# A change to a kernel

A Trainium2 kernel in raw Bass. Each change is traced through the code before it is run; then its result is given, and at the end why.

## The inputs

From the reference program:

~~~python
D_MODEL = 1024
BATCH = 1
SEQ = 256
DEPTH = 2
D_MIX = 1024
M_HEADS = 4
M_HEAD_DIM = 96
M_WIDTH = M_HEADS * M_HEAD_DIM
M_CHUNK = 128
CONV_WIDTH = 4
A_HEADS = 6
A_NOPE = 64
A_ROPE = 32
A_QK_DIM = A_NOPE + A_ROPE
A_V_DIM = 64
A_WIDTH = A_HEADS * A_V_DIM
A_Q_RANK = 256
A_KV_RANK = 128
ROPE_THETA = 10000.0
Q_BLOCK = 128
C_GROUPS = 4
C_GROUP_DIM = 64
C_WIDTH = C_GROUPS * C_GROUP_DIM
C_CHUNK = 128
IN_SIZES = (M_WIDTH, M_WIDTH, M_WIDTH, M_WIDTH, M_HEADS, M_HEADS,
            A_Q_RANK, A_KV_RANK, A_ROPE, C_WIDTH, C_WIDTH)
D_IN = 4 * M_WIDTH + 2 * M_HEADS + A_Q_RANK + A_KV_RANK + A_ROPE + 2 * C_WIDTH
N_GROUPS = 4
EXPERTS_PER_GROUP = 8
N_EXPERTS = N_GROUPS * EXPERTS_PER_GROUP
TOP_K = 2
D_EXPERT = 256
MOE_BLOCK = 256
EPS = 1e-6
DEPTH_2 = 1
HEAD_DIM = 64
N_HEADS_MOBA = 8
N_HEADS_SB = 8
WIDTH_MOBA = N_HEADS_MOBA * HEAD_DIM
WIDTH_SB = N_HEADS_SB * HEAD_DIM
MOBA_BLOCK = 256
MOBA_TOPK = 3
MOBA_Q_CHUNK = 16
SB_Q_BLOCK = 128
REL_BUCKETS = 32
def setup_inputs(seed=0):
    out = dict(first_inputs(seed))
    for name, value in second_inputs(seed + 1).items():
        if name != "x":
            out[name + "_2"] = value
    return out
def setup_inputs(seed=0):
    import zlib
    import numpy as np
    out = dict(_drawn_inputs(seed))
    spreads = {}
    factors = {'m_conv_b': 3.403,
     'a_q_norm': 4.251,
     'a_q_head_norm': 4.554,
     'a_k_head_norm': 3.703,
     'c_v_norm': 8.0,
     'mix_out_norm': 3.014,
     'ffn_norm': 2.776,
     'b_group': 7.808,
     'b_expert': 4.423,
     'norm_w_2': 8.0,
     'merge_gate_b_2': 41.656,
     'q_norm_w_2': 8.0,
     'k_norm_w_2': 8.0,
     'rel_bias_2': 5.98}
    for name, (base, spread) in spreads.items():
        noise = np.random.default_rng([zlib.crc32(name.encode()), seed]).standard_normal(out[name].shape)
        drawn = base * np.exp(spread * noise) if base else spread * noise
        out[name] = jnp.asarray(drawn.astype(out[name].dtype))
    for name, factor in factors.items():
        out[name] = (out[name] * factor).astype(out[name].dtype)
    return out
~~~

## The kernel

This version passes the check below. Parts that the changes do not touch are left out, as marked.

~~~python
from contextlib import ExitStack
import concourse.bass as bass
import numpy as np
from concourse import mybir
F32 = mybir.dt.float32
BF16 = mybir.dt.bfloat16
I32 = mybir.dt.int32
ALU = mybir.AluOpType
ACT = mybir.ActivationFunctionType
AX = mybir.AxisListType
P = 128
SEQ = 256
NT = SEQ // P
# ... lines 14 to 19 left out
NE = N_GROUPS * PER_GROUP
DE = 256
CELL = 64
PAIRS = NE // 2
ARENA = 19200
CELLS_OVER = 8
# ... lines 26 to 39 left out
HALF = 512
# ... lines 41 to 51 left out
    before = {0: [0], 1: [1], 2: [3], 3: [5], 4: [7], 5: [8], 6: [9], 7: [10], 8: [11]}[h]
    after = {1: [2], 2: [4], 3: [6]}.get(h, [])
# ... lines 54 to 112 left out
class Chain:
    def __init__(self, eng, sem, base=0):
        self.eng, self.sem, self.n = eng, sem, base
    def note(self, ins):
        self.n = self.n + 1
        ins.then_inc(self.sem, 1)
    def __call__(self, ins):
        self.note(ins)
        self.eng.wait_ge(self.sem, self.n)
def program(nc, io, out, mixer=True, second=True):
    with ExitStack() as ctx:
        def sb(name, shape, dt=F32):
            return ctx.enter_context(nc.sbuf_tensor(name, shape, dt))
        def sem(name):
            return ctx.enter_context(nc.semaphore(name))
        bank = [ctx.enter_context(nc.psum_tensor(f"bank{b}", [P, HALF], F32)) for b in range(8)]
# ... lines 129 to 137 left out
        late = ctx.enter_context(nc.sbuf_tensor("arena", [P, ARENA], F32))
# ... lines 139 to 160 left out
        def nxt(*shape):
            n = 1
            for w in shape:
                n *= w
            at[0] += n
            return place(at[0] - n, *shape)
        logits = nxt(NT, N_GROUPS + NE)
        groupwork = nxt(NT, 3, N_GROUPS)
        scores = nxt(NT, NE)
        work = nxt(NT, NE)
        pick = nxt(NT, 2, NE)
        rowmax = nxt(NT)
        expin = nxt(NT, 8)
        expout = nxt(NT, 8)
        gates = nxt(2, NT)
        slot_of = nxt(2, NT)
        position = nxt(NT + 1, NE)
        over = nxt(3, NE)
        overlist = nxt(CELLS_OVER, NE)
# ... lines 180 to 201 stand in the diff
        conv_raw = place(0, 2 * M_HEADS, 3 + SEQ)
        prob = place(0, 2, 3 * P)
        probT = place(6 * P, 2, 3 * P)
        at[0] = 2 * M_HEADS * (3 + SEQ)
        turned_at = at[0]
        conv_out = nxt(2 * M_HEADS, SEQ)
        decay = nxt(NT, M_HEADS, P)
        qkT = place(turned_at, 2 * A_HEADS, SEQ)
        gate_raw = place(turned_at + 2 * M_HEADS * SEQ, C_GROUPS, P)
        proj_a = nxt(NT, A_COLS)
        b_at = at[0]
        proj_b = nxt(NT, B_COLS)
        kv = place(b_at, NT, A_HEADS, NOPE + V_DIM)
        qk = nxt(NT, 2 * A_HEADS, QK_DIM)
        diag_at = at[0]
        qk_square = nxt(2 * A_HEADS, QK_DIM)
# ... lines 218 to 342 left out
        def full(eng, plan, name):
            b, n = plan[name]
            eng.wait_ge(filled[b], n)
            return bank[b]
# ... lines 347 to 361 left out
        xf_ready = sem("xf_ready")
        xf_turned = sem("xf_turned")
        xfT_ready = sem("xfT_ready")
        logits_done = sem("logits_done")
        exp_wanted = sem("exp_wanted")
        exp_done = sem("exp_done")
        picked = sem("picked")
        rest_ready = sem("rest_ready")
        parts_ready = sem("parts_ready")
        counted = sem("counted")
        over_ready = sem("over_ready")
        acc_done = sem("acc_done")
        slots_ready = sem("slots_ready")
        gates_ready = sem("gates_ready")
        rows_made = sem("rows_made")
# ... lines 377 to 383 stand in the diff
        extra = [pair_sems(f"over{l}") for l in range(DEPTH)]
        extra_slots = [sem(f"over{l}_slots_ready") for l in range(DEPTH)]
        extra_rows_made = [sem(f"over{l}_rows_made") for l in range(DEPTH)]
        extra_rows = [sem(f"over{l}_rows_ready") for l in range(DEPTH)]
        extra_landed = [[sem(f"over{l}_landed{par}") for par in range(2)] for l in range(DEPTH)]
        extra_freed = [[sem(f"over{l}_freed{par}") for par in range(2)] for l in range(DEPTH)]
        UP_LO, UP_HI, DOWN = (2, 5), (3, 0), (4, 1)
        of_pair = [1, 1, 0, 0, 0, 1]
        over_land = [[extra_landed[l][par] for par in of_pair] for l in range(DEPTH)]
        over_wait = [[extra_freed[l][par] for par in of_pair] for l in range(DEPTH)]
        over_free = [{s: extra_freed[l][of_pair[s]] if s in DOWN else None for s in range(RING)}
                     for l in range(DEPTH)]
        OVER_BYTES = 160
        START_BANKS = (4, 7, 6, 4)
        mixer_uses = [2 if s < 2 else 1 for s in range(RING)] if mixer else [0] * RING
        layer_uses = [b + PAIRS // 2 for b in mixer_uses]
        pair_bytes = [32 if s in DOWN else 64 for s in range(RING)]
        layer_lands = [16 * b + PAIRS // 2 * n for b, n in zip(mixer_uses, pair_bytes)]
# ... lines 402 to 409 left out
        def _(sp):
            for t in range(NT):
                sp.dma_start(x[:, t, :], io["x"][0, t * P:(t + 1) * P, :]).then_inc(loaded_x[t], 16)
            def load_pair(l, par, experts, lands, frees, used):
                for h, s in ((0, UP_LO[par]), (1, UP_HI[par])):
                    sp.wait_ge(frees[s], used(s))
                    for w, name in ((0, "w1"), (1, "w3")):
# ... lines 417 to 441 left out
            for l in range(DEPTH):
                if mixer:
# ... lines 444 to 454 left out
                    for s in range(2):
                        sp.wait_ge(freed[s], l * layer_uses[s] + 2)
                        sp.dma_start(unit_view(s, HALF), io["w_out"][l, :, s * HALF:(s + 1) * HALF].rearrange(
                            "(k p) n -> p k n", p=P)).then_inc(landed[s], 16)
                with sp.Fori(0, PAIRS // 2) as j:
# ... lines 460 to 463 left out
                n_over = sp.value_load(overint[0:1, l, CELLS_OVER:CELLS_OVER + 1], min_val=0, max_val=2)
                with sp.If(n_over > 0):
                    for s in range(RING):
                        sp.wait_ge(freed[s], (l + 1) * layer_uses[s] + 1)
                    with sp.Fori(0, n_over) as j:
# ... lines 469 to 473 left out
                with sp.Else():
                    sp.nop()
            if second:
# ... lines 477 to 482 left out
                def columns(name):
                    c = COLUMNS.index(name) * HALF
                    unit(name, io["w_in_2"][0, :, c:c + HALF])
# ... lines 486 to 503 left out
                for name in SECOND_UNITS[RING:]:
# ... lines 505 to 510 left out
                    else:
                        n = int(name[-1])
                        unit(name, io["w_out_2"][0, :, n * HALF:(n + 1) * HALF])
# ... lines 514 to 519 left out
        def _(pool):
# ... lines 521 to 537 left out
            for l in range(DEPTH):
# ... lines 539 to 563 left out
                                head_rstd_ready)
                if l:
                    pool.wait_ge(over_ready, l)
                pool.dma_start(w_router[:, :, 0:N_GROUPS], io["w_group"][l].rearrange("(p k) g -> p k g", p=P))\
                    .then_inc(loaded_ffn, 16)
                pool.dma_start(w_router[:, :, N_GROUPS:], io["w_expert"][l].rearrange("(p k) g -> p k g", p=P))\
                    .then_inc(loaded_ffn, 16)
                pool.dma_start(router_bias[:, 0:N_GROUPS], io["b_group"][l:l + 1, :].broadcast_to([P, N_GROUPS]))\
                    .then_inc(loaded_ffn, 16)
                pool.dma_start(router_bias[:, N_GROUPS:], io["b_expert"][l:l + 1, :].broadcast_to([P, NE]))\
                    .then_inc(loaded_ffn, 16)
                if mixer:
                    pool.wait_ge(y_rows, NT * (l + 1))
                elif l:
                    pool.wait_ge(xf_ready, NT * l)
                else:
# ... lines 580 to 587 stand in the diff
            if second:
                pool.wait_ge(xf_ready, NT * PER * DEPTH)
                load_gain("norm_w_2", 0)
                norm(PER * DEPTH)
                pool.wait_ge(s_sums_ready, 1)
                rstd_of(s_rstd, s_sums, S_DIM, s_rstd_ready)
        @block.tensor
        def _(pe):
            def gather(quarter, it, S, dst, release=None):
                pe.wait_ge(S["hot_ready"], it + 1)
                for k in range(2):
                    for t in range(NT):
                        for i in range(3):
                            ins = pe.matmul(dst[:, 2 * k * P:2 * (k + 1) * P], xf_parts[i][:, t, 2 * quarter + k, :],
                                            onehot[:, t, :], start=(t == 0 and i == 0), stop=(t == NT - 1 and i == 2))
                            if release is not None and k == 0 and t == 0 and i == 0:
                                ins.then_inc(release, 1)
# ... lines 605 to 615 stand in the diff
                        at = i * SEQ + t * P
                        ins = pe.matmul(dst[:, at:at + P], columns[:, i, t:t + 1].broadcast_to([P, P]), ident,
                                        start=True, stop=True)
                return ins
            def expert_pair(par, it, q, S, land, free, lands):
                pe.wait_ge(S["y_ready"], 2 * q + 1)
                for h, s in ((0, UP_LO[par]), (1, UP_HI[par])):
                    pe.wait_ge(land[s], lands(s))
                    view = up_view(s)
                    for k in range(4):
                        if par == 0 and k % 2 == 0:
                            pe.wait_ge(S["xg_ready"], 4 * it + (2 * h + k // 2 + 1))
                        for e in range(2):
                            at = P * par + CELL * e
                            ins = pe.matmul(bank[5][CELL * e:CELL * (e + 1), :], xg[:, 4 * h + k, at:at + CELL],
                                            view[:, e, :, k, :],
                                            start=(h == 0 and k == 0), stop=(h == 1 and k == 3))
                            if par == 1 and h == 0 and k == 0 and e == 0:
                                ins.then_inc(free[DOWN[0]], 1)
                            if h == 1 and k == 0 and e == 0 and free[UP_LO[par]] is not None:
                                ins.then_inc(free[UP_LO[par]], 1)
                ins.then_inc(S["up_done"], 1)
# ... lines 638 to 644 stand in the diff
                    ins = pe.transpose(bank[7][:, c * P:(c + 1) * P],
                                       hidden[:, par, :].rearrange("p (f c) -> p c f", c=2)[:, c, :], ident)
                ins.then_inc(S["turn_done"], 1)
# ... lines 648 to 654 stand in the diff
                    gather(2, it + 1, S, bank[4])
                s = DOWN[par]
                pe.wait_ge(land[s], lands(s))
                pe.wait_ge(S["turned_ready"], q + 1)
                for n in range(2):
                    for c in range(2):
                        for e in range(2):
                            ins = pe.matmul(bank[5 + n][CELL * e:CELL * (e + 1), :],
                                            turned[:, par, c, CELL * e:CELL * (e + 1)],
                                            down_view(s)[:, e, c, n * HALF:(n + 1) * HALF],
                                            start=(c == 0), stop=(c == 1))
                    ins.then_inc(S["down_done"], 1)
                if par == 1:
                    pe.wait_ge(S["xg_ready"], 4 * it + 7)
                    gather(3, it + 1, S, bank[4], free[s])
            zeros = const["zeros"].bitcast(BF16)
            def zero_acc(first):
                for b in range(4):
                    ins = pe.matmul(bank[b][:, :], zeros[:, 0:P], zeros, start=first, stop=not first,
                                    skip_group_check=True)
                return ins
            pe.wait_ge(loaded_consts, 16)
            for s in range(RING):
                pe.nop().then_inc(freed[s], 1)
            def turn(m):
                for t in range(NT):
                    pe.wait_ge(xf_ready, NT * m + t + 1)
                    for half in range(2):
# ... lines 683 to 685 left out
                        for i in range(4):
                            ins = pe.transpose(bank[4 + u % 2][:, i * P:(i + 1) * P], xf[:, t, 4 * half + i, :], ident)
                        ins.then_inc(xf_turned, 1)
                pe.wait_ge(xfT_ready, 4 * m + 4)
            def mix(l):
                plan = plans[l]
                hd = slice(0, M_DIM)
                def open_bank(name):
# ... lines 694 to 696 left out
                    return bank[b]
# ... lines 698 to 701 left out
                def token_unit(u, t, release=None):
# ... lines 703 to 706 left out
                    for k in range(KD):
                        ins = pe.matmul(dst[:, 0:w], xfT[:, k, t * P:(t + 1) * P], unit_view(u, w)[:, k, :],
                                        start=(k == 0), stop=(k == KD - 1))
                        if release is not None and k == 0:
                            ins.then_inc(freed[release], 1)
                    done(ins, name)
                def head_unit(u, i, name, release=None):
                    dst = open_bank(name)
                    lands(u, 1)
                    for h in range(2):
                        for k in range(KD):
# ... lines 718 to 720 left out
                            if release is not None and h == 0 and k == 0:
                                ins.then_inc(freed[release], 1)
# ... lines 723 to 888 left out
                for n in range(2):
                    lands(n, 2)
                    for t in range(NT):
                        name = f"out{2 * t + n}"
                        dst = open_bank(name)
                        for k in range(KD):
                            ins = pe.matmul(dst[:, :], xfT[:, k, t * P:(t + 1) * P], unit_view(n, HALF)[:, k, :],
# ... lines 896 to 899 left out
            for l in range(DEPTH):
# ... lines 901 to 905 left out
                for t in range(NT):
                    for k in range(KD):
                        ins = pe.matmul(bank[6][:, t * 36:(t + 1) * 36], xfT[:, k, t * P:(t + 1) * P],
# ... lines 909 to 916 left out
                pe.matmul(bank[7][:, 0:NE], const["before"], work[:, 0, :], start=True, stop=True)
                pe.matmul(bank[7][:, NE:2 * NE], const["before"], work[:, 1, :], start=True, stop=False)
                pe.matmul(bank[7][:, NE:2 * NE], ones, work[:, 0, :], start=False, stop=True)
                pe.matmul(bank[7][:, 2 * NE:3 * NE], ones, work[:, 0, :], start=True, stop=False)
                pe.matmul(bank[7][:, 2 * NE:3 * NE], ones, work[:, 1, :], start=False, stop=True)\
                    .then_inc(counted, 1)
                pe.wait_ge(slots_ready, l + 1)
                spread_rows(bank[5], slot_of).then_inc(rows_made, 1)
                pe.wait_ge(parts_ready, l + 1)
                it0 = l * (PAIRS // 2 + 1)
                for quarter, b in enumerate(START_BANKS):
                    if quarter == 3:
                        pe.wait_ge(main["xg_ready"], 4 * it0 + 1)
                    gather(quarter, it0, main, bank[b])
                pe.wait_ge(gates_ready, l + 1)
                pe.wait_ge(main["xg_ready"], 4 * it0 + 3)
                spread_rows(bank[6], gates).then_inc(rows_made, 1)
                pe.wait_ge(rows_ready, 2 * l + 1)
                with pe.Fori(0, PAIRS // 2) as j:
                    for par in range(2):
                        expert_pair(par, j + it0, 2 * j + (l * PAIRS + par), main, landed, freed,
# ... lines 938 to 944 stand in the diff
                with pe.If(n_over > 0):
                    S = extra[l]
                    for par in range(2):
                        pe.nop().then_inc(extra_freed[l][par], 1)
                    pe.nop().then_inc(S["gathered"], 4)
                    pe.wait_ge(extra_slots[l], 1)
                    spread_rows(bank[5], slot_of).then_inc(extra_rows_made[l], 1)
                    pe.wait_ge(extra_rows[l], 1)
                    with pe.Fori(0, n_over) as j:
# ... lines 954 to 960 stand in the diff
                    combine(1, n)
                zero_acc(False).then_inc(acc_done, 1)
            def last_block():
                plan = plan2
                def open_bank(name):
                    b, n = plan[name]
                    pe.wait_ge(drained[b], n - 1)
                    return bank[b]
                def done(ins, name):
                    ins.then_inc(filled[plan[name][0]], 1)
                def unit(name, cols):
                    s, n = unit2[name]
                    pe.wait_ge(landed[s], DEPTH * layer_lands[s] + 16 * n)
                    return ring[s][:, :].rearrange("p (k n) -> p k n", n=cols)
                behind = []
# ... lines 976 to 978 left out
                def token_tile(u, t):
                    dst = open_bank(f"{u}{t}")
                    w = unit(u, HALF)
# ... lines 982 to 989 left out
                def pair_unit(u):
                    w = unit(u, HALF)
# ... lines 992 to 1027 left out
                def first_stage(h):
# ... lines 1029 to 1031 left out
                    pe.matmul(dst[:, 0:SEQ], k[:, 0:P], q, start=True, stop=False, skip_group_check=True)
                    done(pe.matmul(dst[:, SEQ:3 * P], k[:, P:], q[:, P:], start=False, stop=False,
                                   skip_group_check=True), f"z{h}")
# ... lines 1035 to 1038 left out
                def second_stage(h):
# ... lines 1040 to 1042 left out
                    pe.matmul(dst[:, 0:SEQ], const["fromon"], log[:, 0:SEQ], start=False, stop=False,
                              skip_group_check=True)
                    pe.matmul(dst[:, P:SEQ], ones, log[:, SEQ:], start=False, stop=False, skip_group_check=True)
                    done(pe.matmul(dst[:, SEQ:3 * P], const["fromon"], log[:, SEQ:], start=False, stop=True,
                                   skip_group_check=True), f"r{h}")
# ... lines 1048 to 1085 left out
                for t in range(NT):
                    for n in range(2):
                        for a, u in enumerate(("upa", "upb")):
# ... lines 1089 to 1091 left out
                            for k in range(4):
                                ins = pe.matmul(dst[:, :], s_oT[:, a, k, t * P:(t + 1) * P],
                                                w[:, k, n * HALF:(n + 1) * HALF], start=(k == 0), stop=(k == 3))
# ... lines 1095 to 1103 left out
                for n in range(2):
                    w = unit(f"out{n}", HALF)
# ... lines 1106 to 1110 left out
                        done(ins, f"out{2 * t + n}")
            if second:
                turn(PER * DEPTH)
                last_block()
        @block.scalar
        def _(act):
            step = Chain(act, act_step)
            def copy_quarter(quarter, it, S, src):
                act.wait_ge(S["gathered"], 4 * it + (quarter + 1))
                act.activation(xg[:, 2 * quarter:2 * quarter + 2, :], src[:, :].rearrange("p (k s) -> p k s", k=2),
                               ACT.Copy).then_inc(S["xg_ready"], 1)
            def expert_pair(par, it, q, S):
                act.wait_ge(S["up_done"], q + 1)
                act.activation(silu[:, par, :], bank[5][:, 0:DE], ACT.Silu).then_inc(S["silu_ready"], 1)
                if par == 1:
                    for quarter in range(3):
# ... lines 1127 to 1133 stand in the diff
                for t in range(NT):
                    if m == 0:
                        act.wait_ge(loaded_x[t], 16)
                    else:
                        act.wait_ge(x_tile_ready if t == 0 else x_ready, m)
                    if m or t:
                        act.wait_ge(squares, NT * m + t)
                    act.activation(square, x[:, t, :], ACT.Square, accum_out=stats[:, t:t + 1])\
                       .then_inc(squares, 1)
                for u in range(4 * m, 4 * m + 4):
                    act.wait_ge(xf_turned, u + 1)
                    t, half = u % 4 // 2, u % 2
                    act.activation(xfT[:, 4 * half:4 * half + 4, t * P:(t + 1) * P],
                                   bank[4 + u % 2][:, :].rearrange("p (k s) -> p k s", k=4), ACT.Copy)\
                       .then_inc(xfT_ready, 1)
            def mix(l):
                plan = plans[l]
                hd = slice(0, M_DIM)
                def copy_out(name, dst, src):
                    src_bank = full(act, plan, name)
                    act.activation(dst, src(src_bank), ACT.Copy).then_inc(left(plan, name), 1)
                def token_unit(u, t):
                    c0, c1 = UNIT_COLS[u][0] - A_COLS, UNIT_COLS[u][1] - A_COLS
                    src = full(act, plan, f"u{u}t{t}")
                    if c0 < A_COLS < c1:
                        w = A_COLS - c0
                        step(act.activation(proj_a[:, t, c0:], src[:, 0:w], ACT.Copy))
                        ins = act.activation(proj_b[:, t, 0:c1 - A_COLS], src[:, w:c1 - c0], ACT.Copy)
                    elif c0 < A_COLS:
                        ins = act.activation(proj_a[:, t, c0:c1], src[:, 0:c1 - c0], ACT.Copy)
                    else:
                        ins = act.activation(proj_b[:, t, c0 - A_COLS:c1 - A_COLS], src[:, 0:c1 - c0], ACT.Copy)
                    ins.then_inc(left(plan, f"u{u}t{t}"), 1)
                def heads(name, first):
                    copy_out(name, conv_raw[hd, first:first + 2, 3:],
# ... lines 1169 to 1235 left out
            for l in range(DEPTH):
# ... lines 1237 to 1245 left out
                it0 = l * (PAIRS // 2 + 1)
                act.wait_ge(rows_made, 2 * l + 1)
                act.activation(slot_rows, bank[5][:, :].rearrange("p (i s) -> p i s", i=2), ACT.Copy)\
                   .then_inc(rows_ready, 1)
                for quarter, b in enumerate(START_BANKS):
                    copy_quarter(quarter, it0, main, bank[b])
                act.wait_ge(rows_made, 2 * l + 2)
                act.activation(gate_rows, bank[6][:, :].rearrange("p (i s) -> p i s", i=2), ACT.Copy)\
                   .then_inc(rows_ready, 1)
                with act.Fori(0, PAIRS // 2) as j:
                    for par in range(2):
                        expert_pair(par, j + it0, 2 * j + (l * PAIRS + par), main)
                act.wait_ge(over_ready, l + 1)
                n_over = act.value_load(overint[0:1, l, CELLS_OVER:CELLS_OVER + 1], min_val=0, max_val=2)
                with act.If(n_over > 0):
                    S = extra[l]
                    act.nop().then_inc(S["xg_ready"], 4)
                    act.wait_ge(extra_rows_made[l], 1)
                    act.activation(slot_rows, bank[5][:, :].rearrange("p (i s) -> p i s", i=2), ACT.Copy)\
                       .then_inc(extra_rows[l], 1)
                    with act.Fori(0, n_over) as j:
                        for par in range(2):
                            expert_pair(par, j, 2 * j + par, S)
                with act.Else():
                    act.nop()
            def last_block():
                plan = plan2
                def copy_out(name, dst, src, scale=1.0):
                    src_bank = full(act, plan, name)
                    act.activation(dst, src(src_bank), ACT.Copy, scale=scale).then_inc(left(plan, name), 1)
# ... lines 1276 to 1324 left out
                    if h == 4:
                        copied(act, plan, "za0", "za1", "zb0", "zb1")
                        act.activation(s_z, s_z, ACT.Silu).then_inc(s_silu_ready, 1)
                for i in range(4):
                    a, t = i // 2, i % 2
                    copy_out(f"oT{i}", s_oT[:, a, :, t * P:(t + 1) * P],
                             lambda b: b[:, :].rearrange("p (k s) -> p k s", k=4))
                act.wait_ge(s_gates_in, 1)
                act.activation(s_gates, s_gates, ACT.Sigmoid).then_inc(s_gate_ready, 1)
                for u in range(4):
                    t, half = u // 2, u % 2
                    copy_out(f"yT{u}", xfT[:, 4 * half:4 * half + 4, t * P:(t + 1) * P],
                             lambda b: b[:, :].rearrange("p (k s) -> p k s", k=4))
            if second:
                norm_turn(PER * DEPTH)
                last_block()
# ... lines 1341 to 1348 stand in the diff
                for t in range(NT):
                    link(dve.tensor_scalar(hotwork[:, :], slots_gathered[:, :], slot_of[:, 0, t:t + 1], None,
                                           ALU.is_equal))
                    ins = dve.scalar_tensor_tensor(onehot[:, t, :], slots_gathered[:, :], slot_of[:, 1, t:t + 1],
                                                   hotwork[:, :], ALU.is_equal, ALU.add)
                    if t < NT - 1:
                        link(ins)
                ins.then_inc(S["hot_ready"], 1)
# ... lines 1357 to 1384 stand in the diff
                    dve.wait_ge(S["gathered"], 4 * it + 4)
# ... lines 1386 to 1398 stand in the diff
                rev = const["rev"][:, 0:n].unsqueeze(1).broadcast_to([P, NT, n])
                link(dve.tensor_reduce(m, src, AX.X, ALU.max))
                link(dve.tensor_tensor(dst, src, mb, ALU.is_equal))
                link(dve.tensor_tensor(dst, dst, rev, ALU.mult))
                link(dve.tensor_reduce(m, dst, AX.X, ALU.max))
                link(dve.tensor_tensor(dst, dst, mb, ALU.is_equal))
            def route(l):
                gl, el = logits[:, :, 0:N_GROUPS], logits[:, :, N_GROUPS:]
                bias = router_bias[:, :].unsqueeze(1).broadcast_to([P, NT, 36])
                gw = [groupwork[:, :, i, :] for i in range(3)]
                rb = lambda n: rowmax[:, :].unsqueeze(2).broadcast_to([P, NT, n])
                dve.wait_ge(logits_done, l + 1)
                step(dve.tensor_copy(logits[:, :, :], bank[6][:, 0:72].rearrange("p (t n) -> p t n", t=NT)))
                step(dve.tensor_tensor(gw[0], gl, bias[:, :, 0:N_GROUPS], ALU.add))
                first_of(gw[1], gw[0], N_GROUPS, step)
                step(dve.tensor_scalar(gw[2], gw[1], -1.0, -NEG, ALU.add, ALU.mult))
# ... lines 1415 to 1423 left out
                step(dve.tensor_reduce(rowmax[:, :], gl, AX.X, ALU.max))
                step(dve.tensor_tensor(expin[:, :, 0:N_GROUPS], gl, rb(N_GROUPS), ALU.subtract))
                step(dve.tensor_tensor(gw[2], expin[:, :, 0:N_GROUPS], gw[1], ALU.mult))
                step(dve.tensor_reduce(expin[:, :, 4:5], gw[2], AX.X, ALU.add))
                step(dve.tensor_reduce(rowmax[:, :], scores[:, :, :], AX.X, ALU.max))
                for i in range(2):
                    step(dve.tensor_tensor(scores[:, :, :], pick[:, :, i, :], el, ALU.mult))
                    step(dve.tensor_reduce(expin[:, :, 5 + i:6 + i], scores[:, :, :], AX.X, ALU.add))
                dve.tensor_tensor(expin[:, :, 5:7], expin[:, :, 5:7], rb(2), ALU.subtract).then_inc(exp_wanted, 1)
                dve.wait_ge(counted, l + 1)
                step(dve.tensor_copy(position[:, :, :], bank[7][:, 0:3 * NE].rearrange("p (t e) -> p t e", e=NE)))
# ... lines 1435 to 1439 left out
                dve.nop().then_inc(slots_ready, 1)
            def find_slots():
                for i in range(2):
                    step(dve.tensor_tensor(scores[:, :, :], pick[:, :, i, :], biased, ALU.mult))
                    step(dve.tensor_reduce(slot_of[:, i, :], scores[:, :, :], AX.X, ALU.add))
            def finish_route(l):
                dve.wait_ge(exp_done, l + 1)
                step(dve.tensor_reduce(expin[:, :, 0:1], expout[:, :, 0:N_GROUPS], AX.X, ALU.add))
# ... lines 1448 to 1454 left out
            def overflow(l):
# ... lines 1456 to 1470 left out
                step(dve.tensor_reduce(oversum[:, 0:CELLS_OVER], overlist[:, :, :], AX.X, ALU.add))
# ... lines 1472 to 1477 left out
                step(dve.tensor_tensor(b, total, cells, ALU.subtract))
                step(dve.tensor_scalar(b, b, float(CELL), float(CELL * (NE - 1)), ALU.mult, ALU.add))
                step(dve.tensor_tensor(b, b, const["cell64"], ALU.subtract))
# ... lines 1481 to 1517 left out
            def mix(l):
# ... lines 1519 to 1543 left out
                dve.scalar_tensor_tensor(log_f, z[:, :, 4:8], 0.0, gate_in[:, :, 2, 4:8], ALU.min, ALU.subtract)\
# ... lines 1545 to 1556 left out
                def causal_max(name, t):
# ... lines 1558 to 1562 left out
                    step(dve.tensor_reduce(run_max[:, t, :], masked, AX.X, ALU.max))
                def decays(t):
# ... lines 1565 to 1569 left out
                    dve.tensor_tensor(decay[:, t, :, :], spread(const["causal_t"].unsqueeze(1), M_HEADS, P), src,
                                      ALU.subtract).then_inc(left(plan, name), 1)
# ... lines 1572 to 1591 left out
                step(dve.tensor_tensor(rel, z[:, :, 0:4], cum[:, :, 0, :], ALU.subtract))
# ... lines 1593 to 1603 left out
                dve.tensor_reduce(head_sums[:, 4:12].rearrange("p (t g) -> p t g", t=NT),
                                  v_square.rearrange("p t (g d) -> p t g d", g=C_GROUPS), AX.X, ALU.add)\
# ... lines 1606 to 1617 left out
                step(dve.tensor_tensor(small_exp[:, 0, :], carry, run_max[:, 1, :], ALU.subtract))
# ... lines 1619 to 1634 left out
                for t in range(NT):
# ... lines 1636 to 1638 left out
                    ins = dve.tensor_reduce(head_sums[:, 12 + 12 * t:24 + 12 * t], qk_square, AX.X, ALU.add)
# ... lines 1640 to 1646 left out
                for t in range(NT):
# ... lines 1648 to 1652 left out
                    dve.nop().then_inc(pt_ready, 1)
# ... lines 1654 to 1658 left out
                dve.nop().then_inc(kw_ready, 1)
# ... lines 1660 to 1664 left out
                for t in range(NT):
# ... lines 1666 to 1680 left out
                    step(dve.tensor_tensor(a, w[0], w[1], ALU.subtract))
# ... lines 1682 to 1710 left out
                for h in range(A_HEADS):
# ... lines 1712 to 1717 left out
                    step(dve.tensor_reduce(soft[:, h, 0, 0:1], prob[:, h % 2, 0:P], AX.X, ALU.max))
                    step(dve.tensor_reduce(soft[:, h, 0, 1:2], prob[:, h % 2, P:], AX.X, ALU.max))
# ... lines 1720 to 1723 left out
                    elif h == 1:
                        step(dve.tensor_reduce(head_sums[:, 0:8].rearrange("p (t h) -> p t h", t=NT),
                                               m_square.rearrange("p t (h d) -> p t h d", h=M_HEADS), AX.X, ALU.add))
                        step(dve.tensor_tensor(c_square, out_c, out_c, ALU.mult))
                    elif h == 2:
                        dve.tensor_reduce(head_sums[:, 8:16].rearrange("p (t h) -> p t h", t=NT),
                                          c_square.rearrange("p t (h d) -> p t h d", h=C_GROUPS), AX.X, ALU.add)\
# ... lines 1731 to 1757 left out
                for t in range(NT):
                    a = rows[:, t, M_WIDTH:M_WIDTH + A_WIDTH]
                    step(dve.tensor_tensor(a_square, a, a, ALU.mult))
                    dve.tensor_reduce(head_sums[:, 16 + 6 * t:22 + 6 * t],
                                      a_square.rearrange("p (h d) -> p h d", d=V_DIM), AX.X, ALU.add)\
                       .then_inc(head_sums_ready, 1)
                    dve.wait_ge(head_sums_ready, 5 * l + 4 + t)
                for t in range(NT):
                    rstds(5 + t)
                    a = rows[:, t, M_WIDTH:M_WIDTH + A_WIDTH]
                    h = a.rearrange("p (h d) -> p h d", d=V_DIM)
                    step(dve.tensor_tensor(h, h, spread(head_rstd[:, 16 + 6 * t:22 + 6 * t].unsqueeze(2), A_HEADS,
                                                        V_DIM), ALU.mult))
                    dve.tensor_tensor(a, a, gain[:, M_WIDTH:M_WIDTH + A_WIDTH], ALU.mult).then_inc(y_rows, 1)
                for n in range(2):
                    for t in range(NT):
                        name = f"out{2 * t + n}"
                        src = full(dve, plan, name)
                        xs = x[:, t, n * HALF:(n + 1) * HALF]
                        dve.tensor_tensor(xs, xs, src[:, :], ALU.add).then_inc(left(plan, name), 1)
                        copied(dve, plan, name)
                        if (t, n) == (0, 1):
                            dve.nop().then_inc(x_tile_ready, 1)
# ... lines 1781 to 1787 stand in the diff
                if mixer:
                    norm(PER * l, "p (k i) -> p k i", 3 * l + 1)
                    if l == 0:
                        rope_tables()
                    mix(l)
                norm(PER * (l + 1) - 1, "p (i k) -> p k i", 3 * (l + 1) if mixer else l + 1)
                dve.wait_ge(xf_ready, NT * PER * (l + 1))
                step(dve.tensor_copy(xf_parts[0], xf[:, :, :, :]))
                dve.tensor_tensor(xf_rest, xf[:, :, :, :], xf_parts[0], ALU.subtract).then_inc(rest_ready, 1)
                dve.wait_ge(loaded_ffn, ROUTER_LOADS * (l + 1))
                route(l)
                it0 = l * (PAIRS // 2 + 1)
                link = Chain(dve, main["vec"], l * LAYER_LINKS)
                for i in range(2):
                    step(dve.tensor_scalar(slots_gathered[:, i * P:(i + 1) * P], const["iota"], float(i * P), None,
                                           ALU.add))
                plain_hot(it0, main, link)
                finish_route(l)
                dve.nop().then_inc(gates_ready, 1)
                step(dve.tensor_copy(lane_slot, const["lane"]))
                dve.wait_ge(rows_ready, 2 * l + 1)
                overflow(l)
                dve.wait_ge(rows_ready, 2 * l + 2)
                with dve.Fori(0, PAIRS // 2) as j:
                    for par in range(2):
                        expert_pair(par, j + it0, 2 * j + (l * PAIRS + par), main,
                                    LOOP_LINKS * j + (l * LAYER_LINKS + PLAIN_LINKS + par * (PLAIN_LINKS + PAIR_LINKS)))
                n_over = dve.value_load(overint[0:1, l, CELLS_OVER:CELLS_OVER + 1], min_val=0, max_val=2)
                with dve.If(n_over > 0):
                    S = extra[l]
                    dve.nop().then_inc(S["hot_ready"], 1)
# ... lines 1819 to 1825 stand in the diff
                            expert_pair(par, j, 2 * j + par, S,
                                        LOOP_LINKS * j + par * (PLAIN_LINKS + PAIR_LINKS))
                with dve.Else():
                    dve.nop()
                dve.wait_ge(acc_done, l + 1)
                for t in range(NT):
                    for n in range(2):
                        xs = x[:, t, n * HALF:(n + 1) * HALF]
                        ins = dve.tensor_tensor(xs, xs, bank[2 * t + n][:, :], ALU.add)
                        if (t, n) != (NT - 1, 1):
                            step(ins)
                    if t == 0:
                        dve.nop().then_inc(x_tile_ready, 1)
                ins.then_inc(x_ready, 1)
            def last_block():
                plan = plan2
# ... lines 1842 to 1845 left out
                for t in range(NT):
                    copied(dve, plan, f"qa{t}", f"ka{t}")
                    step(dve.tensor_tensor(s_square, s_qk[:, t, :], s_qk[:, t, :], ALU.mult))
                    ins = dve.tensor_reduce(s_sums[:, n * t:n * (t + 1)],
                                            s_square.rearrange("p (h d) -> p h d", h=n), AX.X, ALU.add)
# ... lines 1851 to 1860 left out
                dve.nop().then_inc(f_ready, 1)
# ... lines 1862 to 1870 left out
                dve.nop().then_inc(s_qk_ready, 1)
                def merge_tile(name):
# ... lines 1873 to 1875 left out
                    at = "ab".index(name[1]) * D + int(name[2]) * HALF
                    src = full(dve, plan, name)
                    dve.tensor_tensor(s_gates[:, t, at:at + HALF], src[:, :],
                                      xf[:, :, :, :].rearrange("p t k i -> p (t k i)")[:, at:at + HALF], ALU.add)\
# ... lines 1880 to 1883 left out
                for h in range(S_HEADS + 1):
                    front, back = step_tiles(h)
                    if h < S_HEADS:
# ... lines 1887 to 1895 left out
                        step(dve.tensor_reduce(s_soft[:, h, 0, 0:1], p[:, 0:P], AX.X, ALU.max))
                        step(dve.tensor_reduce(s_soft[:, h, 0, 1:2], p[:, P:], AX.X, ALU.max))
# ... lines 1898 to 1932 left out
                dve.nop().then_inc(s_gates_in, 1)
# ... lines 1934 to 1939 left out
                for t in range(NT):
                    for n in range(2):
                        at = n * HALF
                        dst = rows[:, t, at:at + HALF]
                        src = full(dve, plan, f"ya{t}{n}")
                        dve.tensor_tensor(dst, s_gates[:, t, at:at + HALF], src[:, :], ALU.mult)\
                           .then_inc(left(plan, f"ya{t}{n}"), 1)
                        src = full(dve, plan, f"yb{t}{n}")
                        g = s_gates[:, t, D + at:D + at + HALF]
# ... lines 1949 to 1954 left out
                for n in range(2):
                    for t in range(NT):
                        name = f"out{2 * t + n}"
                        src = full(dve, plan, name)
                        xs = x[:, t, n * HALF:(n + 1) * HALF]
                        dve.tensor_tensor(xs, xs, src[:, :], ALU.add).then_inc(left(plan, name), 1)
                        copied(dve, plan, name)
                        if (t, n) == (0, 1):
                            dve.nop().then_inc(x_tile_ready, 1)
                dve.nop().then_inc(x_ready, 1)
# ... lines 1965 to 1967 left out
_INS = ["x", "positions", "attn_norm", "w_in", "m_conv_w", "m_conv_b", "m_gate_bias", "a_q_norm", "a_kv_norm",
        "a_w_uq", "a_w_ukv", "a_q_head_norm", "a_k_head_norm", "c_v_norm", "c_w_s", "c_b_s", "mix_out_norm",
        "w_out", "ffn_norm", "w_group", "b_group", "w_expert", "b_expert", "w1", "w3", "w2",
# ... lines 1971 to 1986 left out
~~~

## The check

Each version is built for the chip and then run in the instruction-level simulator with its race detector on. The run must end, and the outputs must be finite and agree with the reference within bounds. A version can fail by a data race, a semaphore race, a deadlock, NaN or inf, wrong values, a read of memory that it has not written, or a refusal by the build. The simulator fills memory that was never written with NaN and refuses most reads of bytes that still belong to an earlier tile.

## Change 1, to the kernel above

~~~diff
--- before.py
+++ after.py
@@ -180,22 +180,17 @@
         oversum = nxt(CELLS_OVER + 1)
         slots_gathered = nxt(2 * P)
         onehot = nxt(NT * P).bitcast(BF16).rearrange("p (t s) -> p t s", t=NT)
-        onehot_words = nxt(2, SEQ // 2)
-        onehotT = onehot_words.rearrange("p a s -> p (a s)").bitcast(BF16).rearrange("p (a s) -> p a s", a=2)
+        onehotT = nxt(2, SEQ)
         hotwork = nxt(2 * P)
-        tokens_hot = nxt(3, SEQ)
+        tokens_hot = nxt(2, SEQ)
         slot_rows = nxt(2, SEQ)
         gate_rows = nxt(2, SEQ)
         lane_slot = nxt(1)
-        slot_gate = nxt(3)
         xg = nxt(KD, 2 * P)
         silu = nxt(2, DE)
         hidden = nxt(2, DE)
         turned = nxt(2, 2, P)
-        y_words = nxt(2, 3 * HALF)
-        y_parts = y_words.rearrange("p a n -> p (a n)").bitcast(BF16)\
-            .rearrange("p (a i n c) -> p a i n c", a=2, i=3, n=2)
-        y_rest = nxt(2, HALF)
+        y = nxt(2, 2, HALF)
         biased = nxt(NT, NE)
         xf_parts = [nxt(NT * D // 2).bitcast(BF16).rearrange("p (t k i) -> p t k i", t=NT, k=KD) for _ in range(3)]
         xf_rest = nxt(NT, KD, P)
@@ -377,7 +372,7 @@
         rows_ready = sem("rows_ready")
         stored = sem("stored")
         PAIR_SEMS = ("hot_ready", "turn_done", "gathered", "xg_ready", "up_done", "silu_ready",
-                     "hidden_ready", "turned_ready", "down_done", "high_ready", "y_ready", "low_ready", "vec")
+                     "hidden_ready", "turned_ready", "down_done", "y_ready", "vec")
         def pair_sems(tag):
             return {n: sem(f"{tag}_{n}") for n in PAIR_SEMS}
         main = pair_sems("main")
@@ -580,8 +575,8 @@
                     pool.wait_ge(loaded_consts, 16)
                 load_gain("ffn_norm", l)
                 norm(m + PER - 1)
-                pool.memset(y_words[:, 1, :], 0.0)
-                pool.memset(onehot_words[:, 1, :], 0.0)
+                pool.memset(y[:, 1, :, :], 0.0)
+                pool.memset(onehotT[:, 1, :], 0.0)
                 pool.wait_ge(rest_ready, l + 1)
                 step(pool.tensor_copy(xf_parts[1], xf_rest))
                 pool.tensor_tensor(xf_parts[2], xf_rest, xf_parts[1], ALU.subtract).then_inc(parts_ready, 1)
@@ -605,11 +600,10 @@
                 ins.then_inc(S["gathered"], 1)
             def combine(par, n, release=None):
                 for t in range(NT):
-                    for i in range(3):
-                        ins = pe.matmul(bank[2 * t + n][:, :], onehotT[:, par, t * P:(t + 1) * P],
-                                        y_parts[:, par, i, n, :], start=False, stop=False, skip_group_check=True)
-                        if release is not None and t == 0 and i == 0:
-                            ins.then_inc(release, 1)
+                    ins = pe.matmul(bank[2 * t + n][:, :], onehotT[:, par, t * P:(t + 1) * P], y[:, par, n, :],
+                                    start=False, stop=False, skip_group_check=True)
+                    if release is not None and t == 0:
+                        ins.then_inc(release, 1)
             def spread_rows(dst, columns):
                 for i in range(2):
                     for t in range(NT):
@@ -638,7 +632,7 @@
                 if par == 1:
                     pe.wait_ge(S["xg_ready"], 4 * it + 4)
                     gather(0, it + 1, S, bank[4], free[UP_HI[par]])
-                pe.wait_ge(S["low_ready"], 2 * q + 1)
+                pe.wait_ge(S["y_ready"], 2 * q + 1)
                 combine(1 - par, 0, None if par else free[UP_HI[par]])
                 pe.wait_ge(S["hidden_ready"], q + 1)
                 for c in range(2):
@@ -648,7 +642,7 @@
                 if par == 1:
                     pe.wait_ge(S["xg_ready"], 4 * it + 5)
                     gather(1, it + 1, S, bank[4])
-                pe.wait_ge(S["low_ready"], 2 * q + 2)
+                pe.wait_ge(S["y_ready"], 2 * q + 2)
                 combine(1 - par, 1)
                 if par == 1:
                     pe.wait_ge(S["xg_ready"], 4 * it + 6)
@@ -938,7 +932,6 @@
                                     lambda s: j * pair_bytes[s]
                                     + (l * layer_lands[s] + 16 * mixer_uses[s] + pair_bytes[s]))
                 pe.wait_ge(main["y_ready"], 2 * (l + 1) * PAIRS + 2)
-                pe.wait_ge(main["low_ready"], 2 * (l + 1) * PAIRS + 2)
                 pe.wait_ge(main["xg_ready"], 4 * it0 + 4 * (PAIRS // 2 + 1))
                 pe.wait_ge(over_ready, l + 1)
                 n_over = pe.value_load(overint[0:1, l, CELLS_OVER:CELLS_OVER + 1], min_val=0, max_val=2)
@@ -954,7 +947,7 @@
                         for par in range(2):
                             expert_pair(par, j, 2 * j + par, S, over_land[l], over_free[l],
                                         lambda s: j * OVER_BYTES + OVER_BYTES)
-                    pe.wait_ge(S["low_ready"], n_over * 4 + 2)
+                    pe.wait_ge(S["y_ready"], n_over * 4 + 2)
                 with pe.Else():
                     pe.nop()
                 for n in range(2):
@@ -1127,7 +1120,7 @@
                         copy_quarter(quarter, it + 1, S, bank[4])
                 for n in range(2):
                     act.wait_ge(S["down_done"], 2 * q + (n + 1))
-                    act.activation(y_parts[:, par, 0, n, :], bank[5 + n][:, :], ACT.Copy).then_inc(S["high_ready"], 1)
+                    act.activation(y[:, par, n, :], bank[5 + n][:, :], ACT.Copy).then_inc(S["y_ready"], 1)
                 if par == 1:
                     copy_quarter(3, it + 1, S, bank[4])
             def norm_turn(m):
@@ -1341,8 +1334,7 @@
         @block.vector
         def _(dve):
             step = Chain(dve, vec_step)
-            PLAIN_LINKS, SLOT_LINKS, SPLIT_LINKS = 2 * NT, 7, 2
-            PAIR_LINKS = SLOT_LINKS + SPLIT_LINKS
+            PLAIN_LINKS, PAIR_LINKS = 2 * NT, 4
             LOOP_LINKS = PLAIN_LINKS + 2 * PAIR_LINKS
             LAYER_LINKS = PLAIN_LINKS + PAIRS // 2 * LOOP_LINKS
             def plain_hot(it, S, link):
@@ -1357,28 +1349,14 @@
                 dve.wait_ge(S["hot_ready"], it + 1)
                 link(dve.tensor_scalar(slots_gathered[:, :], slots_gathered[:, :], 2.0 * P, None, ALU.add))
             def pair_hot(par, link):
-                first, w0, w1 = [tokens_hot[:, i, :] for i in range(3)]
+                w0, w1 = [tokens_hot[:, i, :] for i in range(2)]
                 s0, s1 = slot_rows[:, 0, :], slot_rows[:, 1, :]
-                link.note(dve.tensor_scalar(first, s0, lane_slot[:, 0:1], None, ALU.is_equal))
                 link.note(dve.scalar_tensor_tensor(w0, s0, lane_slot[:, 0:1], gate_rows[:, 0, :],
                                                    ALU.is_equal, ALU.mult))
                 link(dve.scalar_tensor_tensor(w1, s1, lane_slot[:, 0:1], gate_rows[:, 1, :],
                                               ALU.is_equal, ALU.mult))
-                link.note(dve.scalar_tensor_tensor(onehotT[:, par, :], s1, lane_slot[:, 0:1], first,
-                                                   ALU.is_equal, ALU.add))
-                link(dve.tensor_tensor(w0, w0, w1, ALU.add))
                 link.note(dve.tensor_scalar(lane_slot, lane_slot, float(P), None, ALU.add))
-                link(dve.tensor_reduce(slot_gate[:, 0:1], w0, AX.X, ALU.add))
-            def split_rows(par, q, S, link):
-                for n in range(2):
-                    dve.wait_ge(S["high_ready"], 2 * q + (n + 1))
-                    dve.tensor_tensor(y_rest[:, n, :], bank[5 + n][:, :], y_parts[:, par, 0, n, :], ALU.subtract)\
-                       .then_inc(S["y_ready"], 1)
-                    dve.wait_ge(S["y_ready"], 2 * q + (n + 3))
-                    link(dve.tensor_copy(y_parts[:, par, 1, n, :], y_rest[:, n, :]))
-                for n in range(2):
-                    dve.tensor_tensor(y_parts[:, par, 2, n, :], y_rest[:, n, :], y_parts[:, par, 1, n, :],
-                                      ALU.subtract).then_inc(S["low_ready"], 1)
+                link(dve.tensor_tensor(onehotT[:, par, :], w0, w1, ALU.add))
             def expert_pair(par, it, q, S, links):
                 link = Chain(dve, S["vec"], links)
                 if par == 0:
@@ -1386,13 +1364,11 @@
                     plain_hot(it + 1, S, link)
                 pair_hot(par, link)
                 dve.wait_ge(S["silu_ready"], q + 1)
-                dve.scalar_tensor_tensor(hidden[:, par, :], silu[:, par, :], slot_gate[:, 0:1],
-                                         bank[5][:, DE:2 * DE], ALU.mult, ALU.mult)\
+                dve.tensor_tensor(hidden[:, par, :], silu[:, par, :], bank[5][:, DE:2 * DE], ALU.mult)\
                    .then_inc(S["hidden_ready"], 1)
                 dve.wait_ge(S["turn_done"], q + 1)
                 dve.tensor_copy(turned[:, par, :, :], bank[7][:, 0:2 * P].rearrange("p (c s) -> p c s", c=2))\
                    .then_inc(S["turned_ready"], 1)
-                split_rows(par, q, S, link)
             def first_of(dst, src, n, link):
                 m = rowmax[:, :]
                 mb = rowmax[:, :].unsqueeze(2).broadcast_to([P, NT, n])
@@ -1781,7 +1757,6 @@
                 dve.nop().then_inc(x_ready, 1)
             dve.wait_ge(loaded_consts, 16)
             dve.nop().then_inc(main["y_ready"], 2)
-            dve.nop().then_inc(main["low_ready"], 2)
             for t in range(NT):
                 dve.wait_ge(loaded_x[t], 16)
             for l in range(DEPTH):
@@ -1819,7 +1794,6 @@
                     dve.wait_ge(main["gathered"], 4 * it0 + 4 * (PAIRS // 2 + 1))
                     dve.nop().then_inc(extra_slots[l], 1)
                     dve.nop().then_inc(S["y_ready"], 2)
-                    dve.nop().then_inc(S["low_ready"], 2)
                     dve.wait_ge(extra_rows[l], 1)
                     with dve.Fori(0, n_over) as j:
                         for par in range(2):
~~~

### Trace

1. Hunks in order.
 - Buffers: `onehotT` becomes fp32 `nxt(2, SEQ)`. `tokens_hot` goes from 3 rows to 2. `slot_gate`, `y_parts` and `y_rest` go; `y = nxt(2, 2, HALF)` arrives.
 - `PAIR_SEMS` loses `high_ready` and `low_ready`.
 - Pool memsets now name `y[:, 1, :, :]` and `onehotT[:, 1, :]`.
 - `combine`: one fp32 matmul per t into bank 2t+n, release on t == 0.
 - PE waits on `low_ready` become `y_ready`, in the pair body, after the loop and in the overflow branch.
 - ACT copies bank 5+n to `y[:, par, n, :]` and increments `y_ready`.
 - DVE: `PAIR_LINKS` 9 to 4. `pair_hot` puts gates into `onehotT`, `hidden` becomes a plain product, and `split_rows` with its call is gone. The `low_ready` starting increments go.

2. Space. `onehotT` grows by 256 words, `tokens_hot` shrinks by 256, `slot_gate` by 3, y storage from 3072+1024 to 2048. The sum falls by 2051 words, so nothing overflows. Later tiles (`biased`, `xf_parts`, `xf_rest`) move down. Which mixer tiles they now overlay is partly in left-out lines, and is not guessed at.

3. Are the new operands legal? Stationary `onehotT[:, par, t*P:(t+1)*P]` is fp32 128 x 128; moving `y[:, par, n, :]` is fp32 128 x 512; the output is one 2 KiB bank. The Trainium skill's PSUM page limits one matmul to 512 fp32 columns, which this meets. `zero_acc` opens the banks, and `combine` keeps `start=False`, so it adds.

4. Do the numbers agree? Before: `hidden` scaled each slot by `slot_gate`, and `onehotT` was 0/1. Now w0 = (s0 == lane)*gate0, w1 likewise, `onehotT` = w0 + w1. By linearity of the down product, token = sum of gate times y. Empty slots have zero weights. The result is equal up to rounding.

5. Chain counts. `pair_hot`: w0 `note`, w1 `link`, lane add `note`, `onehotT` `link`: 4 = `PAIR_LINKS`. `plain_hot`: t=0 gives 2, t=1 gives 1, the `slots_gathered` add gives 1: 4 = 2*NT. LOOP_LINKS = 12, and par 1 starts at PLAIN + 8, as passed. The lane add follows the waited w1, so both reads of the old `lane_slot` are finished.

6. `y_ready` values. It starts at 2 from the DVE nop. Pair q=0: PE waits 1, 1 and 2, all met. ACT's first increment needs `down_done` 1, which PE issues after its wait for 2, so the nop always comes first. Pair 1 waits 3 (pair 0, n=0 copied) and 4 (n=1 copied). The last main wait of layer 0 is 2*PAIRS + 2 = 34, equal to 2 + 32. In the overflow branch the 2 comes from `dve.nop().then_inc(S["y_ready"], 2)`, each trip adds 4, and the wait is `n_over * 4 + 2`. No deadlock here.

7. Banks 5 and 6. PE's first write of bank 5 in pair q is behind `y_ready` 2q+1, ACT's read of bank 5 in pair q-1. DVE's read in `hidden` is behind `hidden_ready`, which PE waited on in pair q-1. Bank 6 is written after `y_ready` 2q+2. Both hold.

8. Reuse of `y`. ACT writes `y[:, par]` in pair q after `down_done`. The readers of the old contents are the combines of pair q-1, earlier on PE than that down matmul. The tensor engine page of the Trainium skill states that matmuls complete in program order, so `down_done` covers them.

9. Reuse of `onehotT`. The removed `split_rows` carried waits: `high_ready` 2q+1 and 2q+2, and `y_ready` 2q+3 and 2q+4. `high_ready` came from ACT behind `down_done`, hence behind both combines of pair q on PE. Which wait now keeps DVE's `onehotT` write behind the combine that reads the same half?
 - PE in pair q: `combine(1 - par, 0, ...)`, wait `hidden_ready`, transposes with `turn_done`, wait `y_ready` 2q+2, `combine(1 - par, 1)`, then down.
 - DVE in pair q now ends with wait `turn_done` q+1 and the `turned` copy, then enters pair q+1.
 - `turn_done` precedes `combine(1 - par, 1)` on PE.

10. Next pair par 0, for example q=2 after q=1. DVE first meets `dve.wait_ge(S["gathered"], 4 * it + 4)` with it=1, that is 8. The eighth increment is `gather(3, it + 1, ...)` at the end of pair 1, after its `combine(0, 1)` and down matmuls. That half is closed by this line.

11. Next pair par 1, q=1 after q=0. PE in pair 0 runs `combine(1, 1)`, reading `onehotT[:, 1, :]`, after its `turn_done` increment. DVE passes `turn_done` 1, copies `turned`, and calls `pair_hot(1, link)` at once, because the `gathered` wait is inside `if par == 0`. It computes w0, w1 and the lane add, then writes `onehotT[:, 1, :]`. The `link` waits count only DVE's own instructions, and `silu_ready` comes after the write. Nothing from PE after `turn_done` 1 is waited on.

12. Could another edge close it? `hidden_ready` and `turned_ready` run from DVE to PE, the wrong direction. PE's `turned_ready` wait follows the combine and holds back only the down matmuls. In pair 0 the combine reads memset zeros for `y`, so values may survive there; the unordered read and write of `onehotT` remain. A middle trip (q=8 to 9) is the same, with a live weight: an early write would pair new weights with pair 7's `y`. Two 512-column fp32 matmuls against four short vector ops makes a real overlap plausible, but the fault needs only the missing order.

13. Remaining places. `tokens_hot` is DVE-only and chained. The PE read of new `onehotT` is behind `hidden_ready` of the same pair, issued after the linked write. `turned[:, par]` is rewritten two pairs later, after a `turn_done` that follows the old down matmuls. Both are sound.

14. Weighing. Arithmetic, counts, banks and semaphore totals hold. The missing order on `onehotT[:, 1, :]` between PE's `combine(1, 1)` in a par 0 pair and DVE's `pair_hot(1)` exists from the first loop trip, ahead of any visible value error. The forecast is a data race reported in the first expert pairs of layer 0.

Verdict before the run: it fails with a data race (chance of passing: 5 in 100).

### Result

The version failed with a data race.

~~~text
RaceCondition: Single-core race (core 0)
WRITE(arena) without proper synchronization with prior op READ(arena) which is PE instruction #469, but this WRITE is only synchronized with PE instructions through #468.
Prior Instruction I-1427 :  PE Matmult wait:S[main_y_ready]>=R[PE_tmp_1424] out=[dt.float32@bank1_set:[[512, 128], [1, 512]]] in=[dt.float32@arena_set+9812:[[19200, 128], [1, 512]], dt.float32@arena_set+2643:[[19200, 128], [1, 128]]] start_tensor_calc=False stop_tensor_calc=False tile_size=(128, 128) tile_position=(0, 0) 
Current Instruction I-4944 : DVE TensorTensor out=[dt.float32@arena_set+2643:[[19200, 128], [1, 256]]] in=[dt.float32@arena_set+3155:[[19200, 128], [1, 256]], dt.float32@arena_set+3411:[[19200, 128], [1, 256]]] op=AluOpType.add  update:S[main_vec]++1
  F
~~~

## Trying a fix

Steps 9 and 11 found this. PE #469 is `combine(1, 1)` for t = 0, bank 1, reading arena+2643, `onehotT[:, 1, :]`; DVE I-4944 rewrites it, ordered only through PE #468. A `down_done` wait ending each par 0 pair supplies the order; step 10 covers par 1.

~~~diff
--- before.py
+++ after.py
@@ -1370,4 +1370,6 @@
                 dve.tensor_copy(turned[:, par, :, :], bank[7][:, 0:2 * P].rearrange("p (c s) -> p c s", c=2))\
                    .then_inc(S["turned_ready"], 1)
+                if par == 0:
+                    dve.wait_ge(S["down_done"], 2 * q + 1)
             def first_of(dst, src, n, link):
                 m = rowmax[:, :]
~~~

In pair q, `down_done` 2q+1 comes from a down matmul after `combine(1 - par, 1)`, so DVE cannot reach `pair_hot(1)` early. PE needs only `turned_ready`, issued before the new wait, so no cycle forms; the count fits both semaphore sets, and PE's later increments are in order. What remains is the shifted arena, whose overlays with mixer tiles likely lie in left-out lines and could hide a second race. A pass is favoured. Chance of passing: 84 in 100.

The patched version passed the check.

The run confirms that the missing order on `onehotT[:, 1, :]` is gone in the simulator; the patched version was not run on a chip. The patch cures the fault. It gives up the overlap of the par 1 `w0` and `w1` work with `combine(1, 1)` and the first down matmuls; a wait just before the `onehotT` write would keep more. The try's reason that PE needs only `turned_ready` is too short. Before those down matmuls PE also waits on DVE's `hidden_ready`, on ACT's `y_ready` and `xg_ready` and on `land[s]`. `hidden_ready` too is given before the new wait, and none of the others depends on DVE passing it, so no cycle forms. The forecast's guess at overlays in left-out lines met no reported fault.

## Why change 1 failed

The deciding rule, from the Trainium skill's overview, is that engines are ordered only by semaphores. Before the change, `split_rows` protected these lines: its `high_ready` waits followed `down_done`, which follows the combine on PE. The skill's tensor engine page has matmuls complete in program order, so `down_done` also covers both combine matmuls. A chip has the same gap and could combine with the next pair's weights; not run.

The trace in hindsight. The forecast before the first run was right. Steps 9 and 11 decided it, and they hold. Step 1 is false on one hunk: after the loop the `low_ready` wait is dropped and does not become a `y_ready` wait, and the `y_ready` wait beside it already stood; the forecast does not rest on this. Recounted: 4 links per pair, 12 per trip, 2051 words saved, last main wait of layer 0 34, eighth `gathered` increment in pair 1. The failing run settles the missing order; it does not show whether the overlap would occur in time, which step 12 left as plausible. Step 2 left the mixer overlays to unprinted lines; the pass of the patched version reports no fault from them in the simulator.

To carry over. When a change removes a block of waits from one engine's loop body, check every buffer that the engine rewrites after the place where they stood, in the same trip or the next and for each parity separately. A wait still standing before the write must follow the other engine's last read of the old contents. Here a wait under `if par == 0` guarded only one half of `onehotT`.
